# A change to a kernel

A Trainium2 kernel in raw Bass. Each change is traced through the code before it is run; then its result is given, and at the end why.

## The inputs

From the reference program:

~~~python
D_MODEL = 1024
BATCH = 1
SEQ = 512
DEPTH = 1
CTX_LEN = 256
GRID_W = 64
RET_HEADS = 8
RET_DK = 64
RET_DV = 64
QK_WIDTH = RET_HEADS * RET_DK
RET_WIDTH = RET_HEADS * RET_DV
RET_CHUNK = 128
ROPE_PAIRS_PER_AXIS = RET_DK // 4
ROPE_BASE = 10000.0
FNET_GROUPS = 4
FNET_GROUP_DIM = 128
FNET_WIDTH = FNET_GROUPS * FNET_GROUP_DIM
MIX_WIDTH = RET_WIDTH + FNET_WIDTH
Q_OFF = 0
K_OFF = Q_OFF + QK_WIDTH
V_OFF = K_OFF + QK_WIDTH
G_OFF = V_OFF + RET_WIDTH
F_OFF = G_OFF + RET_WIDTH
IN_WIDTH = F_OFF + FNET_WIDTH
PEER_HEADS = 8
PEER_D_KEY = 256
PEER_N_KEYS = 128
PEER_N_EXPERTS = PEER_N_KEYS * PEER_N_KEYS
PEER_TOPK = 16
PEER_BLOCK = 128
N_MOD = 6
EPS = 1e-6
kernel_name = 'hybrid_retention_fnet_peer_dit_layer'
_drawn_inputs = setup_inputs
def setup_inputs(seed: int = 0) -> dict:
    key = jax.random.key(seed)
    ks = jax.random.split(key, 24)
    f32 = jnp.float32
    def nrm(k, shape, scale):
        return jax.random.normal(k, shape, f32) * scale
    def gain(k, shape):
        return 1.0 + 0.05 * jax.random.normal(k, shape, f32)
    base_decay = -(5.0 + jnp.arange(RET_HEADS, dtype=f32)) * np.float32(np.log(2.0))
    return {
        'x': nrm(ks[0], (BATCH, SEQ, D_MODEL), 1.0),
        'c': nrm(ks[1], (BATCH, D_MODEL), 1.0),
        'ctx': nrm(ks[2], (BATCH, CTX_LEN, D_MODEL), 1.0),
        'c_ctx': nrm(ks[3], (D_MODEL,), 1.0),
        'w_ada': nrm(ks[4], (DEPTH, D_MODEL, N_MOD * D_MODEL), 0.5 * D_MODEL ** -0.5),
        'b_ada': nrm(ks[5], (DEPTH, N_MOD * D_MODEL), 0.01),
        'norm_pre_mix': gain(ks[6], (DEPTH, D_MODEL)),
        'norm_post_mix': gain(ks[7], (DEPTH, D_MODEL)),
        'w_in': nrm(ks[8], (DEPTH, D_MODEL, IN_WIDTH), D_MODEL ** -0.5),
        'ret_decay_fwd': base_decay[None, :] + nrm(ks[9], (DEPTH, RET_HEADS), 0.05),
        'ret_decay_bwd': base_decay[None, :] + nrm(ks[10], (DEPTH, RET_HEADS), 0.05),
        'ret_norm_gain': gain(ks[11], (DEPTH, RET_WIDTH)),
        'w_out': nrm(ks[12], (DEPTH, MIX_WIDTH, D_MODEL), MIX_WIDTH ** -0.5),
        'norm_pre_ffn': gain(ks[13], (DEPTH, D_MODEL)),
        'norm_post_ffn': gain(ks[14], (DEPTH, D_MODEL)),
        'peer_w_query': nrm(ks[15], (DEPTH, D_MODEL, PEER_HEADS * PEER_D_KEY), D_MODEL ** -0.5),
        'peer_sub_keys_1': nrm(ks[16], (DEPTH, PEER_N_KEYS, PEER_D_KEY // 2), (PEER_D_KEY // 2) ** -0.5),
        'peer_sub_keys_2': nrm(ks[17], (DEPTH, PEER_N_KEYS, PEER_D_KEY // 2), (PEER_D_KEY // 2) ** -0.5),
        'peer_u': nrm(ks[18], (DEPTH, PEER_N_EXPERTS, D_MODEL), D_MODEL ** -0.5),
        'peer_v': nrm(ks[19], (DEPTH, PEER_N_EXPERTS, D_MODEL), D_MODEL ** -0.5),
    }
def setup_inputs(seed=0):
    import zlib
    import numpy as np
    out = dict(_drawn_inputs(seed))
    spreads = {}
    factors = {'norm_post_ffn': 3.984}
    for name, (base, spread) in spreads.items():
        noise = np.random.default_rng([zlib.crc32(name.encode()), seed]).standard_normal(out[name].shape)
        drawn = base * np.exp(spread * noise) if base else spread * noise
        out[name] = jnp.asarray(drawn.astype(out[name].dtype))
    for name, factor in factors.items():
        out[name] = (out[name] * factor).astype(out[name].dtype)
    return out
~~~

## The kernel

This version passes the check below. Parts that the changes do not touch are left out, as marked.

~~~python
from contextlib import ExitStack
import math
import numpy as np
import concourse.bass as bass
from concourse import mybir
F32 = mybir.dt.float32
F32R = mybir.dt.float32r
U32 = mybir.dt.uint32
F16 = mybir.dt.float16
ALU = mybir.AluOpType
ACT = mybir.ActivationFunctionType
AX = mybir.AxisListType.X
P = 128
D = 1024
KC = D // P
N = 512
TB = N // P
NCTX = 256
CB = NCTX // P
GRID_W = 64
HEADS = 8
# ... lines 22 to 29 left out
PICKS = PH * TOPK
KEYS = 128
EB = 128
# ... lines 33 to 42 stand in the diff
X_BANKS = (2, 3, 4, 5, 6, 7, 2, 3)
X_EARLY = 6
ACT_COLUMNS = (2, 4, 6)
# ... lines 46 to 67 left out
G_EARLY = 9
# ... lines 69 to 99 left out
def gathers_at():
# ... lines 101 to 103 left out
    first = []
# ... lines 105 to 109 left out
C_C, C_BADA, C_NPM, C_NPF, C_POST, C_RET, C_DECP, C_DECH, C_END = 0, 16, 64, 72, 80, 96, 100, 108, 124
ROPE_KINDS = 6
# ... lines 112 to 117 left out
def plan_units():
    units = []
    for piece in (1, 2, 4, 0, 3):
        units += [("in", piece * W512, j) for j in range(4)]
# ... lines 122 to 128 stand in the diff
    es = ExitStack()
    with es:
        def sem(name):
            return es.enter_context(nc.semaphore(name))
        base = 16896
        K = 1024
        rA = base
        rC = rA + 32 * K
        rH = rC + 16 * K
        rD = rH + 8 * K
        rE = rD + 16 * K
        rJ = rE + 32 * K
        rF = rJ + 16 * K
        rG = rF + 16 * K
        rB = rG + 16 * K
        rI = rB + 16 * K
        rS = rI + 16 * K
        small_at = [rS]
        def at(name, offset, shape, dt=F32):
            return nc.alloc_sbuf_tensor_at(name, [P] + shape, dt, offset=offset)
        def small(name, shape, dt=F32):
            size = 4 * int(np.prod(shape))
            t = at(name, small_at[0], shape, dt)
            small_at[0] += -(-size // 64) * 64
            assert small_at[0] <= 229344
            return t
        hT_hi = at("hT_hi", rA, [KC, N], F32R)
        hT_lo = at("hT_lo", rA + 16 * K, [KC, N], F32R)
        q_dec = at("q_dec", rF, [2, 2, N])
        dec_rows = at("dec_rows", rJ + 12 * K, [PAIRS, 2, P])
        ck_w = [at("ck_w_fwd", rB + 12 * K, [CB, W512]), at("ck_w_bwd", rJ + 8 * K, [CB, W512])]
        k_w = [at("k_w_fwd", rB, [TB - 1, W512]), at("k_w_bwd", rB + 6 * K, [TB - 1, W512])]
        state = [at("state_fwd", rE + 16 * K, [TB, PAIRS, P]), at("state_bwd", rE + 24 * K, [TB, PAIRS, P])]
        xs = at("xs", rC, [TB, D])
        tab_raw = at("tab_raw", rC, [T_END])
# ... lines 164 to 177 stand in the diff
        cxT = at("cxT", rB + 8 * K, [KC, NCTX])
        gate = at("gate", rH, [TB, W512])
        gg_mix = at("gg_mix", rA + 24 * K, [D])
        gg_last = at("gg_last", rH + 4 * K, [D])
        raw = at("raw", rD, [RAW, D])
# ... lines 183 to 185 left out
        rows = [at(f"rows{i}", row_at[i], [D]) for i in range(G_EARLY)]
# ... lines 187 to 195 left out
        cx = at("cx", rJ + 8 * K, [CB, D])
# ... lines 197 to 211 left out
        cT_hi = at("cT_hi", rB, [KC, NCTX], F32R)
        cT_lo = at("cT_lo", rB + 8 * K, [KC, NCTX], F32R)
# ... lines 214 to 237 left out
        grp_w = at("grp_w", rF + 24 * K, [BUFS, CHUNKS, GRP, CHUNK])
        x2_back = at("x2_back", rI, [TB, D])
        fin = at("fin", rA, [TB, D])
        fin_sq = at("fin_sq", rD, [D])
        colp = small("colp", [C_END])
# ... lines 243 to 256 stand in the diff
        lg = small("lg", [24])
        lgt = small("lgt", [6, 24])
        ck_pos = small("ck_pos", [2, CB])
        ck_dec = small("ck_dec", [2, CB, HEADS])
        delta = small("delta", [P])
# ... lines 262 to 269 left out
        low_bits = small("low_bits", [1], U32)
        cp = small("cp", [PICKS], U32)
        sm = small("sm", [TB * PH])
        ids = small("ids", [PICKS], U32)
        sp_w = small("sp_w", [PICKS])
# ... lines 275 to 299 stand in the diff
        xn_done = sem("xn_done")
        tr_done, full_done, full_hi, full_lo = sem("tr_done"), sem("full_done"), sem("full_hi"), sem("full_lo")
        proj_taken, f_rest, rope_step = sem("proj_taken"), sem("f_rest"), sem("rope_step")
        turned = sem("turned")
        dft_r, dft_l = sem("dft_r"), sem("dft_l")
        qk_tr, qk_taken = sem("qk_tr"), sem("qk_taken")
        dft1_done, y_r, y_l, dft2_done, four_r, four_l = (
            sem("dft1_done"), sem("y_r"), sem("y_l"), sem("dft2_done"), sem("four_r"), sem("four_l"))
# ... lines 308 to 341 left out
        def unit_src(n):
            kind, c0, j = units[n]
            src = dram_k[kind].rearrange("(c p) n -> p c n", p=P)
# ... lines 345 to 371 left out
        def _(sp):
            def load_unit(n):
# ... lines 374 to 384 stand in the diff
                    sp.wait_ge(dft2_done, GROUPS)
                    sp.dma_start(x2[:], x.rearrange("(b p) d -> p b d", p=P)).then_inc(x_again, 16)
                if n == RAW:
                    sp.dma_start(rope_sb[:], rope).then_inc(tail_in, 16)
                    sp.dma_start(keys_sb[:], keys).then_inc(tail_in, 16)
                load_unit(n)
            sp.wait_ge(xn_done, 10)
            sp.dma_start(x2_dram.rearrange("(b p) d -> p b d", p=P), x2[:]).then_inc(x2_out, 16)
            def load_u(b):
                if b >= U_RING:
                    sp.wait_ge(u_lo, b - U_RING + 1)
# ... lines 396 to 443 left out
        def _(pool):
# ... lines 445 to 465 left out
            pool.memset(row_start[:, 0:1], 0.0).then_inc(iotas, 1)
            for i0, i1, at0, width in ((1, 4, 16, 8), (4, 8, 40, 4), (8, 16, 56, 1)):
# ... lines 468 to 475 stand in the diff
                pool.dma_start(part_w[u % PART_RING][:], w_ada[kc * P:(kc + 1) * P, (2 + g) * D:(3 + g) * D],
                               ).then_inc(part_in[u % PART_RING], 16)
# ... lines 478 to 480 left out
            def rest(b):
                pool.wait_ge(u_hi, b + 1)
                pool.tensor_tensor(ws_lo[b % 2][:], blk_raw[b % U_RING][:], ws_hi[b % 2][:].bitcast(F32),
                                   ALU.subtract).then_inc(u_lo, 1)
# ... lines 485 to 503 left out
        def _(act):
            act.dma_start(colp[:], cols).then_inc(cols_in, 16)
            act.dma_start(ident[:], ident_in).then_inc(ident_ld, 16)
            act.wait_ge(cols_in, 16)
# ... lines 508 to 560 stand in the diff
                    act.wait_ge(*unit_used(s - 2))
                elif s >= SPLIT:
                    act.wait_ge(*unit_used(s - SPLIT))
                act.activation(ws_hi[slot(s)][:], raw[:, n % RAW, :], ACT.Copy).then_inc(split_hi, 1)
            def take_piece(p):
# ... lines 566 to 568 left out
                for tb in (2, 3, 0, 1) if p == 2 else range(TB):
                    src = ps[:, x_banks[p][tb], :]
                    dst = [k_sb[:, tb, :], v_sb[:, tb, :], (low if tb < 2 else up_hi)[:, tb % 2, :], q_sb[:, tb, :]][p]
                    act.activation(dst, src, ACT.Copy).then_inc(proj_taken, 1)
                for cb in range(CB if p < 2 else 0):
# ... lines 574 to 597 stand in the diff
                    act.activation(lgt[:, 0, :], colp[:, C_DECP:C_END], ACT.Exp).then_inc(lg_act, 1)
                if p == 1:
# ... lines 600 to 602 left out
                    act.activation(tab_hi[:], tab_raw[:], ACT.Copy).then_inc(dft_r, 1)
                if p == 3:
# ... lines 605 to 609 left out
                    act.wait_ge(part_done, parts)
# ... lines 611 to 625 left out
            def round_y(g):
                for t in range(2):
# ... lines 628 to 630 left out
                    act.activation(y_hi[:, g % 2, t, 0:FT], ps[:, 2 * g + t, 0:FT], ACT.Copy).then_inc(y_r, 1)
            def round_four(g):
                act.wait_ge(dft2_done, g + 1)
                act.activation(four_hi[:, g, 0:HALF], ps[:, 2 * g, 0:HALF], ACT.Copy)
                act.activation(four_hi[:, g, HALF:N], ps[:, 2 * g, N - 1:HALF - 1:-1], ACT.Copy).then_inc(four_r, 1)
# ... lines 636 to 638 left out
            round_y(2)
            round_four(1)
# ... lines 641 to 647 stand in the diff
                act.activation(ret_sq[:, c2 % 2, :], ps[:, 2 * c2 + 1, :], ACT.Square).then_inc(rsq_done, 1)
            def root_ret(c2):
                act.wait_ge(rms_done, c2 + 1)
                act.activation(ret_rs[:, c2, :], ret_rs[:, c2, :], ACT.Sqrt).then_inc(rrt_done, 1)
            def round_ret(c2):
                act.wait_ge(mixr_done, c2 + 1)
                act.activation(ret_hi[:, c2, :], mix_r[:, c2, :], ACT.Copy).then_inc(ret_r, 1)
            def take_gain(i):
                act.wait_ge(gg_sum, i + 1)
                act.activation((gg_last if i // 2 else gg_mix)[:, i % 2 * 512:i % 2 * 512 + 512], ps[:, GAIN_BANKS[i], :],
# ... lines 658 to 672 stand in the diff
            round_ret(0)
            round_ret(1)
            round_unit(23)
# ... lines 676 to 680 left out
            def square_y(tb, h):
# ... lines 682 to 684 left out
                act.activation(junk2[:, 0, 0:512], ps[:, 2 * tb + h, :], ACT.Square,
                               accum_out=ss[:, 2 * tb + h:2 * tb + h + 1]).then_inc(ysq_done, 1)
# ... lines 687 to 689 left out
            def square_x(tb):
                for h in range(2):
# ... lines 692 to 694 left out
                    act.activation(junk2[:, 1, 0:512], x2[:, tb, h * 512:h * 512 + 512], ACT.Square,
                                   accum_out=ss[:, 8 + 2 * tb + h:9 + 2 * tb + h]).then_inc(xsq_done, 1)
            def root_x(tb):
                act.wait_ge(xms_done, tb + 1)
                act.activation(rs[:, 4 + tb:5 + tb], rs[:, 4 + tb:5 + tb], ACT.Sqrt, scale=1.0 / D).then_inc(xrt_done, 1)
            for tb in range(TB):
# ... lines 701 to 703 left out
                if tb >= 2:
                    round_unit(26 + tb)
                square_x(tb)
                root_x(tb)
            take_gain(2)
            take_gain(3)
            round_unit(30)
            for m in range(KC):
                if m in ACT_COLUMNS:
                    act.wait_ge(tr_done, 2 * KC + m + 1)
                    for dst in (full2[:, m, :], hT_hi[:, m, :]):
                        last = act.activation(dst, ps[:, X_BANKS[m], :], ACT.Identity, bias=mod2[:, 1, m:m + 1],
                                              scale=mod2_a[:, m:m + 1])
                    last.then_inc(full_hi, 1)
                else:
                    act.wait_ge(full_done, full_count(m))
                    act.activation(hT_hi[:, m, :], full2[:, m, :], ACT.Copy).then_inc(full_hi, 1)
            def take_q(m):
# ... lines 722 to 724 left out
                act.activation(q_t[:, m % 2, :], ps[:, Q_BANKS[m % 2], :], ACT.Copy).then_inc(q_taken, 1)
# ... lines 726 to 756 left out
            def take_w(q):
# ... lines 758 to 761 left out
                for r in range(2):
                    t0 = TOK_STEP * k + 4 * r
                    src = ps[:, 2 + r, :].rearrange("p (t b) -> p b t", t=4)
# ... lines 765 to 800 left out
            for b in range(EB):
# ... lines 802 to 806 left out
                if b % GRP == 0 and b // GRP + BUFS - 1 < GROUPS_V:
                    if b // GRP + BUFS - 1 == GROUPS_V - 1:
                        for half in range(2):
                            act.wait_ge(g_out[half], 16 * (EB // 2))
                    load_group(b // GRP + BUFS - 1)
            act.wait_ge(v_lo, EB)
            for i, tb in enumerate(FIN_ORDER):
                for h in range(2):
# ... lines 815 to 819 left out
                    act.activation(fin_sq[:, 0:512], ps[:, 2 * tb + h, :], ACT.Square,
                                   accum_out=ss[:, 2 * tb + h:2 * tb + h + 1]).then_inc(ysq_done, 1)
                act.wait_ge(yms_done, TB + i + 1)
# ... lines 823 to 840 stand in the diff
                dve.reciprocal(rs[:, first:first + count], rs[:, first:first + count]).then_inc(rs_done, 1)
                dve.wait_ge(rs_done, i + 1)
# ... lines 843 to 908 stand in the diff
                    dve.wait_ge(part_in[u % PART_RING], 16 * (u // PART_RING + 1))
                    if kc == 0:
                        dve.tensor_scalar(part_acc[g][:], part_w[u % PART_RING][:], csil[:, kc, 0:1], None,
                                          ALU.mult).then_inc(part_done, 1)
                    else:
# ... lines 914 to 926 stand in the diff
                    s = tb % 2
                    src = t[:, tb, :].rearrange("p (h a r) -> p h a r", h=HEADS, a=2)
# ... lines 929 to 936 left out
                    for a in range(2):
                        dve.tensor_tensor(one[:, :, a, :], src[:, :, a, :], table(0), ALU.mult).then_inc(rope_step, 1)
# ... lines 939 to 1169 left out
            for tb in range(TB):
# ... lines 1171 to 1176 left out
                dve.reciprocal(rs[:, tb:tb + 1], rs[:, tb:tb + 1]).then_inc(yrs_done, 1)
                dve.wait_ge(yrs_done, tb + 1)
                dve.wait_ge(y_scaled, 2 * tb + 2)
                for h in range(2):
                    part = slice(h * 512, h * 512 + 512)
                    dve.scalar_tensor_tensor(x2[:, tb, part], out_tmp[:, tb, part], rs[:, tb:tb + 1], x2[:, tb, part],
                                             ALU.mult, ALU.add).then_inc(x2_done, 1)
                if tb >= 2:
                    rest_unit(26 + tb)
                sum_x(tb)
            scaled_x(TB - 1)
            for m in range(KC + 1):
                if m < KC and m not in ACT_COLUMNS:
                    dve.wait_ge(tr_done, 2 * KC + m + 1)
                    dve.tensor_scalar(full2[:, m, :], ps[:, X_BANKS[m], :], mod2_a[:, m:m + 1], mod2[:, 1, m:m + 1],
                                      ALU.mult, ALU.add).then_inc(full_done, 1)
                if m == 3:
                    rest_unit(30)
                if m:
                    rest_of(hT_lo[:, m - 1, :], full2[:, m - 1, :], hT_hi[:, m - 1, :], 2 * KC + m - 1)
# ... lines 1197 to 1239 left out
            def search(tb, k, between):
                if tb not in TOP_ORDER[0:2]:
                    best_keys((tb,), (k,), [(h, a) for h in range(PH) for a in range(2)], between)
                first, second = tv[k][:, 0, :, :], tv[k][:, 1, :, :]
# ... lines 1244 to 1385 left out
            for i, tb in enumerate(FIN_ORDER):
# ... lines 1387 to 1400 left out
                for h in range(2):
                    part = slice(h * 512, h * 512 + 512)
                    dve.scalar_tensor_tensor(fin[:, tb, part], fin[:, tb, part], rs[:, tb:tb + 1], x2_back[:, tb, part],
                                             ALU.mult, ALU.add).then_inc(fin_done, 1)
        @block.tensor
        def _(pe):
            def split_mm(o, lh, ll, rh, rl, start, stop):
                pe.matmul(o, lh, rh, start=start, stop=False, skip_group_check=True)
                pe.matmul(o, lh, rl, start=False, stop=False, skip_group_check=True)
                return pe.matmul(o, ll, rh, start=False, stop=stop, skip_group_check=True)
# ... lines 1411 to 1472 stand in the diff
                return hi, lo
            def transpose_pair(m):
                if m >= 4:
                    pe.wait_ge(qk_taken, m - 3)
                for tb in range(TB):
                    src = (k_sb if m < 4 else q_sb)[:, tb, (m % 4) * P:(m % 4 + 1) * P]
                    last = pe.transpose(ps[:, m % 4, tb * P:(tb + 1) * P], src, ident[:])
                last.then_inc(qk_tr, 1)
            def sum_parts(first, last):
                if first == 0:
                    pe.wait_ge(part_done, parts)
# ... lines 1484 to 1518 left out
            for p in range(n_proj):
                for j in range(4):
                    s = 4 * p + j
                    pe.wait_ge(split_lo, s + 1)
                    if p == 4 and j in (1, 2):
                        states(j - 1)
# ... lines 1525 to 1538 stand in the diff
                        if p == 4 and j == 0 and r == 0:
                            pe.wait_ge(mod2_step, 1)
# ... lines 1541 to 1564 left out
            def dft1(g):
                col = slice(g * P, (g + 1) * P)
                for t in range(2):
                    bank = 2 * g + t
# ... lines 1569 to 1614 left out
            def outputs(c2):
                bank = ps[:, 2 * c2 + 1, :]
                pe.wait_ge(qd_done, 2 * c2 + 2)
                pe.wait_ge(st_taken, 4 * TB)
                for d in range(2):
                    for c in range(TB):
                        tok = slice(c * P, (c + 1) * P)
                        pe.matmul(bank[:, tok], state[d][:, c if d == 0 else TB - 1 - c, c2, :],
                                  q_dec[:, c2 % 2, d, tok], start=d == 0 and c == 0, stop=False,
                                  skip_group_check=True)
# ... lines 1625 to 1663 left out
            def out_part(s, tb, start, stop):
                half, j = OUT_UNITS[s - 20]
                hi, lo = unit_k(s)
# ... lines 1667 to 1719 left out
            def query_part(m, kc):
                s = 28 + m
                hi = ws_hi[slot(s)][:].rearrange("p (c n) -> p c n", c=KC)
                lo = ws_lo[slot(s)][:].rearrange("p (c n) -> p c n", c=KC)
# ... lines 1724 to 1752 left out
            def products(b, p, free):
# ... lines 1754 to 1756 left out
                hi = ws_hi[p][:].rearrange("p (c n) -> p c n", c=KC)
                lo = ws_lo[p][:].rearrange("p (c n) -> p c n", c=KC)
# ... lines 1759 to 1828 left out
def tables():
    rows = N // GRID_W
# ... lines 1831 to 1838 left out
    rope = np.ascontiguousarray(kinds.reshape(TB, P, ROPE_KINDS, 32).transpose(1, 0, 2, 3))
# ... lines 1840 to 1846 left out
    small = np.concatenate([np.cos(a), -np.sin(a), np.sin(a)], axis=1) / 256.0
# ... lines 1848 to 1853 left out
    fourier = np.concatenate([big, small, perm[0], perm[1], odd], axis=1)
    return rope, np.ascontiguousarray(fourier.astype(f)), np.eye(P, dtype=f)
def layout(x, c, ctx, c_ctx, w_ada, b_ada, norm_pre_mix, norm_post_mix, w_in, ret_decay_fwd, ret_decay_bwd,
# ... lines 1857 to 1861 left out
    dec = np.stack([np.asarray(ret_decay_fwd)[0], np.asarray(ret_decay_bwd)[0]])
    dec_pairs = np.repeat(dec.reshape(2, PAIRS, 2).transpose(2, 0, 1).reshape(2, 2 * PAIRS), DH, axis=0)
    dec_heads = np.broadcast_to(dec.reshape(1, 2 * HEADS), (P, 2 * HEADS))
    cols = np.concatenate([cc, col(b_ada[0], 6 * KC), col(norm_pre_mix[0], KC), col(norm_pre_ffn[0], KC),
                           col(norm_post_mix[0], KC), col(norm_post_ffn[0], KC), col(ret_norm_gain[0], PAIRS), dec_pairs,
# ... lines 1867 to 1874 stand in the diff
def kernel(**inputs):
    import concourse.bacc as bacc
    from concourse.bass_utils import run_bass_kernel_spmd
    nc = bacc.Bacc("TRN2", target_bir_lowering=False, num_devices=1)
    arrays = {n: np.ascontiguousarray(a) for n, a in layout(**inputs).items()}
# ... lines 1880 to 1887 left out
~~~

## The check

Each version is built for the chip and then run in the instruction-level simulator with its race detector on. The run must end, and the outputs must be finite and agree with the reference within bounds. A version can fail by a data race, a semaphore race, a deadlock, NaN or inf, wrong values, a read of memory that it has not written, or a refusal by the build. The simulator fills memory that was never written with NaN and refuses most reads of bytes that still belong to an earlier tile. The race detector takes semaphore waits and drains, with what follows from them, as order. Queue order serves between TensorE's matmuls and transposes, except in the row-tile case below; on another engine it does not order a compute instruction's write after an earlier compute instruction's read, whatever the distance. It also counts as data races, when nothing orders them, two engines on one PSUM bank and 32-partition quadrant, reads included; two matmuls from different row tiles of one tiling mode into one bank and quadrant; and two Pool instructions in which different Q7 cores both read or both write the same 16 partitions, the cores being counted from each operand's start partition. A wait on an engine's compute instruction covers its earlier compute instructions. Most reads of SBUF or PSUM bytes last written under another tensor's name are refused, padding included.

## Change 1, to the kernel above

~~~diff
--- before.py
+++ after.py
@@ -33,10 +33,7 @@
 NEG = -3.0e38
 RAW = 4
 SPLIT = 4
-ADA_WHOLE = 2
-ADA_HALVES = 2
-WARM = 12
-KEEP = 2
+WARM = 9
 PART_RING = 4
 OUT_UNITS = ((0, 2), (0, 3), (1, 2), (1, 3), (0, 0), (0, 1), (1, 0), (1, 1))
 Q_BANKS = (0, 1)
@@ -122,7 +119,7 @@
     units += [("out", half * W512, j) for half, j in OUT_UNITS]
     units += [("q", c * P, 0) for c in range(2 * PH)]
     return units
-def build(nc, x, ctxt, cols, w_ada, w_in, w_out, w_q, keys, u_t, u_nat, v_nat, rope, fourier, ident_in,
+def build(nc, x, ctxt, cols, ada_mix, w_ada, w_in, w_out, w_q, keys, u_t, u_nat, v_nat, rope, fourier, ident_in,
           out, g_dram, w_dram, x2_dram):
     units = plan_units()
     n_units = len(units)
@@ -164,14 +161,10 @@
         tab_lo = at("tab_lo", rC, [T_END], F32R)
         tab_hi = at("tab_hi", rC + 8 * K, [T_END], F32R)
         x2 = at("x2", rC, [TB, D])
-        ada_w = [at(f"ada_w{k}", rE + 8 * K * k if k < 4 else rF + 8 * K * (k - 4), [2 * D]) for k in range(KC)]
-        ada_hi = [None] * ADA_WHOLE + [at(f"ada_hi{i + ADA_WHOLE}", (rA, rA + 8 * K, rB, rH, rJ, rA)[i], [2 * D], F32R)
-                                       for i in range(KC - ADA_WHOLE)]
-        ada_lo = [None] * ADA_WHOLE + [at(f"ada_lo{k}", rE + 8 * K * k if k < 4 else rF + 8 * K * (k - 4), [2 * D], F32R)
-                                       for k in range(ADA_WHOLE, KC)]
-        mod_rows = at("mod_rows", rI, [2 * D])
-        junk_x = at("junk_x", rA + 16 * K, [D])
-        part_w = [at(f"part_w{i}", (rJ + 8 * K, rJ + 12 * K, rI + 8 * K, rI + 12 * K)[i], [D]) for i in range(PART_RING)]
+        ada_at = (rF, rF + 8 * K, rG, rG + 8 * K, rJ, rI + 8 * K, rI, rH)
+        ada_w = [at(f"ada_w{kc}", ada_at[kc], [KC, 2, P]) for kc in range(KC)]
+        junk_x = at("junk_x", rA + 12 * K, [D])
+        part_w = [at(f"part_w{i}", (rI + 8 * K, rI + 12 * K, rJ + 8 * K, rJ + 12 * K)[i], [D]) for i in range(PART_RING)]
         part_acc = [at(f"part_acc{g}", (rH if g < 2 else rF) + 4 * K * (g % 2), [D]) for g in range(4)]
         diag = [at("diag0", rG + 8 * K, [D]), at("diag1", rB + 8 * K, [D])]
         xT = at("xT", rA + 16 * K, [KC, N])
@@ -243,14 +236,12 @@
         ident = small("ident", [P])
         rope_sb = small("rope_sb", [TB, ROPE_KINDS, 32])
         csil = small("csil", [KC, 4])
-        csil_r = small("csil_r", [KC, 4], F32R)
         ones = small("ones", [P])
         mod2 = small("mod2", [4, KC])
         mod2_a = small("mod2_a", [KC])
         keys_sb = small("keys_sb", [2, KEYS])
         mod_a = small("mod_a", [KC, 2])
         mod_b = small("mod_b", [2 * KC, 2])
-        mod_t = small("mod_t", [2 * KC, 2])
         ss = small("ss", [16])
         rs = small("rs", [8])
         blocks = small("blocks", [P])
@@ -275,25 +266,25 @@
         sp_act = small("sp_act", [PICKS])
         sp_coef = small("sp_coef", [PICKS])
         guard = small("guard", [1])
-        junk = at("junk", rJ + 4 * K, [D])
+        junk = at("junk", rA + 8 * K, [D])
         full2 = at("full2", rI, [KC, N])
         junk2 = at("junk2", rB, [2, D])
         ps = es.enter_context(nc.psum_tensor("ps", [P, 8, 512], F32))
         y_banks = ps[:].rearrange("p (t h) n -> p t (h n)", h=2)
         wide = y_banks[:, TB - 1, :]
+        ada_sums = ps[:, 7, NCTX:NCTX + 4 * KC].rearrange("p (c s t) -> p c s t", s=2, t=2)
         eq = ps[:, 2:6, :].rearrange("p b n -> p (b n)").rearrange("p (h k a) -> p h k a", h=PH, k=TOPK)
-        cols_in, ident_ld, x_in, cx_in = sem("cols_in"), sem("ident_ld"), sem("x_in"), sem("cx_in")
+        cols_in, ident_ld, cx_in = sem("cols_in"), sem("ident_ld"), sem("cx_in")
+        x_in = [sem(f"x_in{tb}") for tb in range(TB)]
         tail_in, dft_in, x_again = sem("tail_in"), sem("dft_in"), sem("x_again")
         ada_in = [sem(f"ada_in{k}") for k in range(KC)]
         part_in = [sem(f"part_in{i}") for i in range(PART_RING)]
         raw_in = [sem(f"raw_in{i}") for i in range(RAW)]
-        ada_r, ada_l = sem("ada_r"), sem("ada_l")
         ada_used, split_hi, split_lo, split_used = (
             sem("ada_used"), sem("split_hi"), sem("split_lo"), sem("split_used"))
         iotas, silu_done, lg_step = sem("iotas"), sem("silu_done"), sem("lg_step")
-        ada_done, rows_out, modc_done, part_done = sem("ada_done"), sem("rows_out"), sem("modc_done"), sem("part_done")
+        part_done = sem("part_done")
         mod2_sum, mod2_step, diag_done, gg_sum = sem("mod2_sum"), sem("mod2_step"), sem("diag_done"), sem("gg_sum")
-        xt_taken, ct_taken = sem("xt_taken"), sem("ct_taken")
         lg_act = sem("lg_act")
         mod_step = sem("mod_step")
         sq_done, ms_done, rt_done, rs_done = sem("sq_done"), sem("ms_done"), sem("rt_done"), sem("rs_done")
@@ -374,11 +365,19 @@
                 if n >= RAW:
                     sp.wait_ge(split_lo, n - RAW + 1)
                 sp.dma_start(unit_dst(n), unit_src(n)).then_inc(raw_in[n % RAW], 16)
-            sp.dma_start(xs[:], x.rearrange("(b p) d -> p b d", p=P)).then_inc(x_in, 16)
+            def load_ada(kc):
+                sp.dma_start(ada_w[kc][:], ada_mix[kc:kc + 1, :, :].rearrange("a p n -> p (a n)")).then_inc(ada_in[kc], 16)
+            for tb in range(TB):
+                sp.dma_start(xs[:, tb, :], x[tb * P:(tb + 1) * P, :]).then_inc(x_in[tb], 16)
+            load_ada(0)
+            load_unit(0)
             sp.dma_start(cx[:], ctxt.rearrange("(b p) d -> p b d", p=P)).then_inc(cx_in, 16)
-            for kc in range(KC):
-                sp.dma_start(ada_w[kc][:], w_ada[kc * P:(kc + 1) * P, 0:2 * D]).then_inc(ada_in[kc], 16)
-            for n in range(n_units):
+            for j in range(1, RAW):
+                load_ada(2 * j - 1)
+                load_ada(2 * j)
+                load_unit(j)
+            load_ada(KC - 1)
+            for n in range(RAW, n_units):
                 if n == 8:
                     sp.dma_start(tab_raw[:], fourier).then_inc(dft_in, 16)
                 if n == 20 + RAW:
@@ -468,8 +467,10 @@
                 pool.iota(row_start[:, i0:i1], [[width, i1 - i0]], base=at0, channel_multiplier=0,
                           allow_small_or_imprecise_dtypes=True).then_inc(iotas, 1)
             pool.iota(low_bits[:], [[0, 1]], base=15, channel_multiplier=0).then_inc(iotas, 1)
-            pool.wait_ge(tr_done, 2 * KC)
+            pool.wait_ge(ada_used, 6)
             for u in range(parts):
+                if u == 2:
+                    pool.wait_ge(tr_done, 2 * KC)
                 if u >= PART_RING:
                     pool.wait_ge(part_done, u - PART_RING + 1)
                 g, kc = divmod(u, KC)
@@ -508,53 +509,23 @@
             act.wait_ge(iotas, 1)
             act.activation(csil[:, :, 0:2], colp[:, C_C:C_BADA].rearrange("p (c t) -> p c t", t=2),
                            ACT.Silu).then_inc(silu_done, 1)
-            act.wait_ge(silu_done, 1)
-            act.activation(csil_r[:, :, 0:2], csil[:, :, 0:2], ACT.Copy).then_inc(silu_done, 1)
-            def squares(srcs, first):
-                for m, (src, bank) in enumerate(srcs):
-                    if first + m:
-                        act.wait_ge(sq_done, first + m)
-                    act.activation(junk[:], src, ACT.Square, accum_out=ss[:, bank:bank + 1]).then_inc(sq_done, 1)
             act.activation(guard[:], csil[:, 0, 2:3], ACT.Sqrt)
-            act.wait_ge(x_in, 16)
-            squares([(xs[:, tb, :], tb) for tb in range(2)], 0)
+            def square(src, bank, done):
+                if done:
+                    act.wait_ge(sq_done, done)
+                act.activation(junk[:], src, ACT.Square, accum_out=ss[:, bank:bank + 1]).then_inc(sq_done, 1)
+            act.wait_ge(x_in[0], 16)
+            square(xs[:, 0, :], 0, 0)
+            act.wait_ge(x_in[2], 16)
+            square(xs[:, 2, :], 2, 1)
             act.wait_ge(ms_done, 3)
             act.activation(rs[:, 0:TB], ss[:, 0:TB], ACT.Sqrt).then_inc(rt_done, 1)
-            act.wait_ge(cx_in, 16)
-            squares([(cx[:, tb, :], TB + tb) for tb in range(CB)], 2)
-            act.wait_ge(ms_done, 4)
-            act.activation(rs[:, TB:TB + CB], ss[:, TB:TB + CB], ACT.Sqrt).then_inc(rt_done, 1)
             def round_full(src, dst, m):
                 act.wait_ge(full_done, m + 1)
                 act.activation(dst, src, ACT.Copy).then_inc(full_hi, 1)
-            def take_x(kc):
-                act.wait_ge(tr_done, 2 * kc + 1)
-                act.activation(xT[:, kc, :], ps[:, 4 + 2 * kc % 4, :], ACT.Copy).then_inc(xt_taken, 1)
-            def round_ada(kc, cols=slice(0, 2 * D)):
-                act.wait_ge(ada_in[kc], 16)
-                if kc == KC - 1:
-                    act.wait_ge(ada_used, ADA_WHOLE + 1)
-                act.activation(ada_hi[kc][:, cols], ada_w[kc][:, cols], ACT.Copy).then_inc(ada_r, 1)
-            take_x(0)
-            take_x(1)
-            round_ada(2)
-            take_x(2)
-            take_x(3)
-            round_ada(3)
-            round_ada(4)
-            take_x(4)
-            take_x(5)
-            round_ada(5)
-            round_ada(6)
-            take_x(6)
-            take_x(7)
-            for half in range(ADA_HALVES):
-                round_ada(KC - 1, slice(half * D, half * D + D))
             def round_unit(n):
                 s = n
                 raw_ready(act, n)
-                if s < SPLIT:
-                    act.wait_ge(ada_used, s + 1)
                 if 20 <= s < 20 + SPLIT:
                     act.wait_ge(ret_done, 2 if s == 20 else PAIRS)
                 elif s in (18, 19):
@@ -574,24 +545,31 @@
                     src = ps[:, c_banks[p][cb], :]
                     act.activation([ck_sb, cv_sb][p][:, cb, :], src, ACT.Copy,
                                    scale=[DH ** -0.5, 1.0][p]).then_inc(proj_taken, 1)
+            def round_column(kc, context):
+                if context:
+                    round_full(cxT[:, kc, :], cT_hi[:, kc, :], 2 * kc + 1)
+                else:
+                    round_full(xT[:, kc, :], hT_hi[:, kc, :], 2 * kc)
             round_unit(0)
-            act.wait_ge(ada_used, KC)
-            act.activation(mod_rows[0:4, 0:D], ps[0:4, 0:2, :].rearrange("p a n -> p (a n)"),
-                           ACT.Copy).then_inc(rows_out, 1)
-            act.wait_ge(ada_done, 1)
-            act.activation(mod_rows[0:4, D:3 * 512], ps[0:4, 2, :], ACT.Copy).then_inc(rows_out, 1)
+            round_column(0, False)
+            act.wait_ge(cx_in, 16)
+            square(cx[:, 0, :], TB, 2)
+            act.wait_ge(ms_done, 5)
+            act.activation(rs[:, TB:TB + CB], ss[:, TB:TB + CB], ACT.Sqrt).then_inc(rt_done, 1)
+            for kc in range(KC):
+                round_column(kc, True)
+                if kc + 1 < KC:
+                    round_column(kc + 1, False)
+                if kc % 2 == 0 and kc < KC - 2:
+                    round_unit(kc // 2 + 1)
             for p in range(n_proj):
                 for j in range(4):
                     if p == n_proj - 1 and j == 2:
                         act.wait_ge(expo_done, HEADS)
                         act.activation(mask[:], mask[:], ACT.Exp).then_inc(mask_done, 1)
                         take_piece(p - 1)
-                    if p or j:
+                    if p:
                         round_unit(4 * p + j)
-                    if p == 0:
-                        for kc in range(2 * j, 2 * j + 2):
-                            round_full(xT[:, kc, :], hT_hi[:, kc, :], 2 * kc)
-                            round_full(cxT[:, kc, :], cT_hi[:, kc, :], 2 * kc + 1)
                 if 0 < p < n_proj - 1:
                     take_piece(p - 1)
                 if p == 0:
@@ -641,7 +619,7 @@
             round_y(3)
             round_four(2)
             round_four(3)
-            def square(c2):
+            def square_ret(c2):
                 act.wait_ge(ret_done, c2 + 1)
                 if c2 >= 2:
                     act.wait_ge(rsum_done, c2 - 1)
@@ -658,15 +636,15 @@
                                ACT.Copy).then_inc(gg_step, 1)
             act.wait_ge(dft1_done, 8)
             take_gain(0)
-            square(0)
+            square_ret(0)
             root_ret(0)
-            square(1)
+            square_ret(1)
             round_unit(20)
             root_ret(1)
-            square(2)
+            square_ret(2)
             take_gain(1)
             root_ret(2)
-            square(3)
+            square_ret(3)
             round_unit(21)
             round_unit(22)
             root_ret(3)
@@ -823,18 +801,15 @@
                 act.activation(rs[:, tb:tb + 1], rs[:, tb:tb + 1], ACT.Sqrt, scale=1.0 / D).then_inc(yrt_done, 1)
         @block.vector
         def _(dve):
-            dve.wait_ge(silu_done, 2)
-            dve.tensor_tensor(csil_r[:, :, 2:4], csil[:, :, 0:2], csil_r[:, :, 0:2].bitcast(F32),
-                              ALU.subtract).then_inc(silu_done, 1)
-            dve.wait_ge(x_in, 16)
-            for tb in (2, 3):
-                if tb == 3:
-                    dve.wait_ge(ms_done, 1)
-                dve.tensor_tensor_reduce(junk_x[:], xs[:, tb, :], xs[:, tb, :], 1.0, 0.0, ALU.mult, ALU.add,
-                                         ss[:, tb:tb + 1]).then_inc(ms_done, 1)
-            def scaled(i, t, first, count):
-                dve.wait_ge(sq_done, 2 * i + 2)
-                dve.wait_ge(ms_done, 2 + i)
+            dve.wait_ge(silu_done, 1)
+            def square(src, bank, done):
+                if done:
+                    dve.wait_ge(ms_done, done)
+                dve.tensor_tensor_reduce(junk_x[:], src, src, 1.0, 0.0, ALU.mult, ALU.add,
+                                         ss[:, bank:bank + 1]).then_inc(ms_done, 1)
+            def scaled(i, t, first, count, by_act, by_dve):
+                dve.wait_ge(sq_done, by_act)
+                dve.wait_ge(ms_done, by_dve)
                 dve.tensor_scalar(ss[:, first:first + count], ss[:, first:first + count], 1.0 / D, EPS, ALU.mult,
                                   ALU.add).then_inc(ms_done, 1)
                 dve.wait_ge(rt_done, i + 1)
@@ -843,66 +818,40 @@
                 for tb in range(count):
                     dve.tensor_scalar(t[:, tb, :], t[:, tb, :], rs[:, first + tb:first + tb + 1], None,
                                       ALU.mult).then_inc(xn_done, 1)
-            scaled(0, xs, 0, TB)
-            scaled(1, cx, TB, CB)
+            dve.wait_ge(x_in[1], 16)
+            square(xs[:, 1, :], 1, 0)
+            dve.wait_ge(x_in[3], 16)
+            square(xs[:, 3, :], 3, 1)
+            scaled(0, xs, 0, TB, 2, 2)
             steps = [0]
             def lgs(ins):
                 steps[0] += 1
                 ins.then_inc(lg_step, 1)
                 dve.wait_ge(lg_step, steps[0])
-            def modulation(bank, bada, gain):
-                rows = ps[:, bank, 0:8 * KC].rearrange("p (c t) -> p c t", t=4)
-                bias = colp[:, bada:bada + 2 * KC].unsqueeze(2).broadcast_to([P, 2 * KC, 2])
-                dve.tensor_tensor(mod_t[:], rows[:, :, 0:2], bias, ALU.add).then_inc(mod_step, 1)
-                dve.wait_ge(mod_step, 1)
-                dve.tensor_tensor(mod_b[:], rows[:, :, 2:4], mod_t[:], ALU.add).then_inc(mod_step, 1)
-                dve.wait_ge(mod_step, 2)
-                dve.scalar_tensor_tensor(mod_a[:], mod_b[:, KC:2 * KC, :], 1.0,
-                                         colp[:, gain:gain + KC].unsqueeze(2).broadcast_to([P, KC, 2]),
-                                         ALU.add, ALU.mult).then_inc(mod_step, 1)
-                dve.wait_ge(mod_step, 3)
-            def take_context(kc):
-                dve.wait_ge(tr_done, 2 * kc + 2)
-                dve.tensor_copy(cxT[:, kc, :], ps[:, 4 + (2 * kc + 1) % 4, 0:NCTX]).then_inc(ct_taken, 1)
-            def rest_ada(kc, half=0, cols=slice(0, 2 * D)):
-                dve.wait_ge(ada_r, kc - ADA_WHOLE + 1 + half)
-                dve.tensor_tensor(ada_lo[kc][:, cols], ada_w[kc][:, cols], ada_hi[kc][:, cols].bitcast(F32),
-                                  ALU.subtract).then_inc(ada_l, 1)
-            for kc in range(4):
-                take_context(kc)
-            rest_ada(2)
-            rest_ada(3)
-            take_context(4)
-            take_context(5)
-            for kc in range(4, KC - 1):
-                rest_ada(kc)
-            for half in range(ADA_HALVES):
-                rest_ada(KC - 1, half, slice(half * D, half * D + D))
-            take_context(6)
-            take_context(7)
-            dve.wait_ge(ada_done, 1)
-            dve.wait_ge(rows_out, 1)
-            dve.tensor_copy(mod_rows[0:4, 3 * 512:2 * D], ps[0:4, 3, :]).then_inc(rows_out, 1)
             def rest_unit(n):
                 dve.wait_ge(split_hi, n + 1)
                 dve.tensor_tensor(ws_lo[slot(n)][:], raw[:, n % RAW, :], ws_hi[slot(n)][:].bitcast(F32),
                                   ALU.subtract).then_inc(split_lo, 1)
-            rest_unit(0)
-            dve.wait_ge(modc_done, 1)
-            modulation(4, C_BADA, C_NPM)
+            def modulation(kc):
+                dve.wait_ge(ada_used, kc + 1)
+                dve.tensor_tensor(mod_b[:, kc::KC, :], ada_sums[:, kc, :, :],
+                                  colp[:, C_BADA + kc:C_BADA + 2 * KC:KC].unsqueeze(2).broadcast_to([P, 2, 2]),
+                                  ALU.add).then_inc(mod_step, 1)
+                dve.wait_ge(mod_step, 2 * kc + 1)
+                dve.tensor_scalar(mod_a[:, kc, :], mod_b[:, KC + kc, :], 1.0, colp[:, C_NPM + kc:C_NPM + kc + 1], ALU.add,
+                                  ALU.mult).then_inc(mod_step, 1)
+                dve.wait_ge(mod_step, 2 * kc + 2)
+            def modulated(kc, context):
+                t, src = ((xT, ps[:, 6, :]), (cxT, ps[:, 7, 0:NCTX]))[context]
+                dve.wait_ge(tr_done, 2 * kc + context + 1)
+                dve.tensor_scalar(t[:, kc, :], src, mod_a[:, kc, context:context + 1], mod_b[:, kc, context:context + 1],
+                                  ALU.mult, ALU.add).then_inc(full_done, 1)
             def rest_of(dst, src, hi, m):
                 dve.wait_ge(full_hi, m + 1)
                 dve.tensor_tensor(dst, src, hi.bitcast(F32), ALU.subtract).then_inc(full_lo, 1)
-            def modulated(kc):
-                for m, t in ((2 * kc, xT), (2 * kc + 1, cxT)):
-                    if kc == 0:
-                        dve.wait_ge(xt_taken, KC)
-                        dve.wait_ge(ct_taken, KC)
-                    dve.tensor_scalar(t[:, kc, :], t[:, kc, :], mod_a[:, kc, m % 2:m % 2 + 1],
-                                      mod_b[:, kc, m % 2:m % 2 + 1], ALU.mult, ALU.add).then_inc(full_done, 1)
-            def modulated_rest(kc):
-                for m, t, hi, lo in ((2 * kc, xT, hT_hi, hT_lo), (2 * kc + 1, cxT, cT_hi, cT_lo)):
-                    rest_of(lo[:, kc, :], t[:, kc, :], hi[:, kc, :], m)
+            def modulated_rest(kc, context):
+                t, hi, lo = ((xT, hT_hi, hT_lo), (cxT, cT_hi, cT_lo))[context]
+                rest_of(lo[:, kc, :], t[:, kc, :], hi[:, kc, :], 2 * kc + context)
             def add_parts(i):
                 for u in part_group(i):
                     g, kc = divmod(u, KC)
@@ -914,13 +863,22 @@
                         dve.wait_ge(part_done, u)
                         dve.scalar_tensor_tensor(part_acc[g][:], part_w[u % PART_RING][:], csil[:, kc, 0:1],
                                                  part_acc[g][:], ALU.mult, ALU.add).then_inc(part_done, 1)
-            for j in range(4):
-                modulated(2 * j)
-                modulated_rest(2 * j)
-                modulated(2 * j + 1)
-                modulated_rest(2 * j + 1)
-                if j < 3:
-                    rest_unit(j + 1)
+            modulation(0)
+            modulated(0, 0)
+            rest_unit(0)
+            modulated_rest(0, 0)
+            dve.wait_ge(cx_in, 16)
+            square(cx[:, 1, :], TB + 1, 3)
+            scaled(1, cx, TB, CB, 3, 4)
+            for kc in range(KC):
+                modulated(kc, 1)
+                modulated_rest(kc, 1)
+                if kc + 1 < KC:
+                    modulation(kc + 1)
+                    modulated(kc + 1, 0)
+                    modulated_rest(kc + 1, 0)
+                if kc % 2 == 0 and kc < KC - 2:
+                    rest_unit(kc // 2 + 1)
             rsteps = [0]
             def rope(t, kind, tbs):
                 for tb in tbs:
@@ -1411,62 +1369,28 @@
             def keep_busy(count):
                 for _ in range(count):
                     pe.matmul(ps[:, 7, :], ones[:], ones[:, 0:1].broadcast_to([P, 512]), start=True, stop=True)
-            def ada_chunk(kc):
+            def ada_products(kc):
                 pe.wait_ge(ada_in[kc], 16)
-                for n in range(4):
-                    last = pe.matmul(ps[0:4, n, :], csil[:, kc, :], ada_w[kc][:, n * 512:(n + 1) * 512],
-                                     start=kc == 0, stop=False, skip_group_check=True)
+                for s in range(2):
+                    for k in range(KC):
+                        last = pe.matmul(ada_sums[:, kc, s, :], ada_w[kc][:, k, s, :], csil[:, k, 0:2], start=k == 0,
+                                         stop=k == KC - 1, skip_group_check=True)
                 last.then_inc(ada_used, 1)
-            def ada_split(kc):
-                halves = ADA_HALVES if kc == KC - 1 else 1
-                for half in range(halves):
-                    cols = range(half * 4 // halves, (half + 1) * 4 // halves)
-                    pe.wait_ge(ada_r, kc - ADA_WHOLE + 1 + half)
-                    for n in cols:
-                        pe.matmul(ps[0:4, n, :], csil_r[:, kc, :], ada_hi[kc][:, n * 512:(n + 1) * 512], start=False,
-                                  stop=False, skip_group_check=True)
-                    pe.wait_ge(ada_l, kc - ADA_WHOLE + 1 + half)
-                    for n in cols:
-                        last = pe.matmul(ps[0:4, n, :], csil_r[:, kc, :], ada_lo[kc][:, n * 512:(n + 1) * 512],
-                                         start=False, stop=kc == KC - 1, skip_group_check=True)
-                    if half < halves - 1:
-                        last.then_inc(ada_used, 1)
-                last.then_inc(ada_used if kc < KC - 1 else ada_done, 1)
-            def transposed(kc):
-                for m in (2 * kc, 2 * kc + 1):
-                    if m < 2:
-                        pe.wait_ge(xn_done, (TB, TB + CB)[m])
-                    if m >= 4:
-                        pe.wait_ge(ct_taken if m % 2 else xt_taken, kc - 1)
-                    for tb in range(CB if m % 2 else TB):
-                        src = (cx if m % 2 else xs)[:, tb, kc * P:(kc + 1) * P]
-                        last = pe.transpose(ps[:, 4 + m % 4, tb * P:(tb + 1) * P], src, ident[:])
-                    last.then_inc(tr_done, 1)
+            def transposed(kc, context):
+                if kc:
+                    pe.wait_ge(full_done, 2 * kc - 1 + context)
+                else:
+                    pe.wait_ge(xn_done, (TB, TB + CB)[context])
+                for tb in range(CB if context else TB):
+                    src = (cx if context else xs)[:, tb, kc * P:(kc + 1) * P]
+                    last = pe.transpose(ps[:, 6 + context, tb * P:(tb + 1) * P], src, ident[:])
+                last.then_inc(tr_done, 1)
             pe.wait_ge(iotas, 2)
             keep_busy(WARM)
             pe.wait_ge(silu_done, 1)
-            ada_chunk(0)
+            ada_products(0)
             pe.wait_ge(ident_ld, 16)
-            for kc in range(4):
-                transposed(kc)
-            ada_chunk(1)
-            transposed(4)
-            transposed(5)
-            pe.wait_ge(silu_done, 3)
-            ada_split(2)
-            ada_split(3)
-            transposed(6)
-            transposed(7)
-            for kc in range(4, KC):
-                ada_split(kc)
-            pe.wait_ge(xt_taken, KC - 1)
-            for ch in range(2 * KC):
-                if ch % KC == 0:
-                    pe.wait_ge(rows_out, 1 if ch == 0 else 3)
-                last = pe.transpose(ps[:, 4, 4 * ch:4 * ch + 4], mod_rows[0:4, ch * P:(ch + 1) * P], ident[0:4, 0:4])
-            last.then_inc(modc_done, 1)
-            pe.wait_ge(ct_taken, KC)
-            keep_busy(KEEP)
+            transposed(0, 0)
             def unit_k(s):
                 hi = ws_hi[slot(s)][:].rearrange("p (c n) -> p c n", c=2)
                 lo = ws_lo[slot(s)][:].rearrange("p (c n) -> p c n", c=2)
@@ -1525,14 +1449,27 @@
                     hi, lo = unit_k(s)
                     rows_of = [(hT_hi, hT_lo, tb, x_banks[p][tb]) for tb in range(TB)]
                     rows_of += [(cT_hi, cT_lo, cb, c_banks[p][cb]) for cb in range(len(c_banks[p]))]
-                    for kk in range(2 if p == 0 else 0):
-                        kc = 2 * j + kk
-                        for r, (th, tl, tb, bank) in enumerate(rows_of):
-                            if r in (0, TB):
-                                pe.wait_ge(full_lo, 2 * kc + 1 + r // TB)
-                            last = split_mm(ps[:, bank, :], th[:, kc, tb * P:(tb + 1) * P],
-                                            tl[:, kc, tb * P:(tb + 1) * P], hi[:, kk, :], lo[:, kk, :], kc == 0,
-                                            kc == KC - 1)
+                    def row_product(kc, r):
+                        th, tl, tb, bank = rows_of[r]
+                        return split_mm(ps[:, bank, :], th[:, kc, tb * P:(tb + 1) * P], tl[:, kc, tb * P:(tb + 1) * P],
+                                        hi[:, kc % 2, :], lo[:, kc % 2, :], kc == 0, kc == KC - 1)
+                    for kc in range(2 * j, 2 * j + 2) if p == 0 else ():
+                        if kc:
+                            transposed(kc, 1)
+                            if kc + 1 < KC:
+                                transposed(kc + 1, 0)
+                        pe.wait_ge(full_lo, 2 * kc + 1)
+                        for r in range(TB):
+                            if kc and r == 2 and kc + 1 < KC:
+                                ada_products(kc + 1)
+                            row_product(kc, r)
+                        if kc == 0:
+                            transposed(1, 0)
+                            ada_products(1)
+                            transposed(0, 1)
+                        pe.wait_ge(full_lo, 2 * kc + 2)
+                        for r in range(TB, TB + CB):
+                            last = row_product(kc, r)
                     for r, (th, tl, tb, bank) in enumerate(rows_of if p else ()):
                         if j == 0 and bank_free[p][r]:
                             pe.wait_ge(proj_taken, bank_free[p][r])
@@ -1867,8 +1804,10 @@
                            dec_heads], axis=1)
     keys = np.stack([np.asarray(peer_sub_keys_1)[0].T, np.asarray(peer_sub_keys_2)[0].T], axis=1)
     u_t = np.asarray(peer_u)[0].reshape(EB, P, KC, P).transpose(0, 3, 2, 1).reshape(EB, P, D)
+    ada = np.asarray(w_ada)[0]
+    ada_mix = ada[:, 0:2 * D].reshape(KC, P, 2, KC, P).transpose(3, 1, 0, 2, 4).reshape(KC, P, 2 * D)
     rope, fourier, ident = tables()
-    return {"x": np.asarray(x)[0], "ctxt": np.asarray(ctx)[0], "cols": cols, "w_ada": np.asarray(w_ada)[0],
+    return {"x": np.asarray(x)[0], "ctxt": np.asarray(ctx)[0], "cols": cols, "ada_mix": ada_mix, "w_ada": ada,
             "w_in": np.asarray(w_in)[0], "w_out": np.asarray(w_out)[0],
             "w_q": np.asarray(peer_w_query)[0], "keys": keys, "u_t": u_t, "u_nat": np.asarray(peer_u)[0], "v_nat": np.asarray(peer_v)[0],
             "rope": rope, "fourier": fourier, "ident_in": ident}
~~~

### Trace

1. The diff, hunk by hunk.
 - Constants: ADA_WHOLE, ADA_HALVES and KEEP go; WARM falls from 12 to 9.
 - `build` and `layout` gain `ada_mix`, eight slabs of [128, 2048].
 - SBUF: the `ada_hi`/`ada_lo` rounding and `mod_rows` go; eight `ada_w` tiles of 8 KiB sit in rF, rG, rJ, rI and rH; `junk`, `junk_x` and `part_w` move; `csil_r` and `mod_t` go.
 - PSUM: `ada_sums` is bank 7, columns 256 to 287.
 - Semaphores: `x_in` becomes four; `ada_r`, `ada_l`, `ada_done`, `rows_out`, `modc_done`, `xt_taken` and `ct_taken` go.
 - SP: loads are reordered.
 - Pool: waits `ada_used` 6, then `tr_done` 16 at u = 2.
 - ACT: squares of x blocks 0 and 2 and cx block 0; `round_column` per kc and side; `square` renamed `square_ret`.
 - DVE: squares of the other blocks; `modulation(kc)` and `modulated(kc, context)` read PSUM directly.
 - PE: `ada_products`, `transposed(kc, context)` into bank 6 (x) or bank 7 columns 0 to 255 (context), interleaved with piece 0.

2. The `ada_mix` layout. `reshape(KC, P, 2, KC, P).transpose(3, 1, 0, 2, 4)` gives [output chunk, row in chunk, k, s, column]. `ada_w[kc][:, k, s, :]` is therefore input chunk k, side s, output chunk kc, 128 by 128. With `csil[:, k, 0:2]` moving, the result is 128 partitions by 2. `mod_b[:, kc::KC, :]` picks kc and KC+kc, and the bias slice `C_BADA + kc : C_BADA + 2*KC : KC` picks the same two. The values agree.

3. Accumulation in bank 7. Each group has start at k = 0 and stop at k = 7, and nothing else is issued between. A later start clears only the bits, per the Trainium skill's PSUM page, so finished sums stay. `keep_busy` wrote the bank earlier on the same queue. This closes.

4. Square counts. ACT: `sq_done` 1 and 2 for x blocks 0 and 2, 3 for cx block 0. DVE: `ms_done` 1 and 2 for x blocks 1 and 3, then 3 from `scaled(0)`, 4 for cx block 1, 5 from `scaled(1)`. ACT waits 3 and 5; `scaled(1, ..., 3, 4)` waits 3 and 4. These agree.

5. `full_done` counts. DVE issues (0,0), (0,1), (1,0), (1,1), ..., so side c of kc gets count 2kc+c+1. ACT's `round_full(..., 2*kc + context)` waits m+1, the same number, and its order is also (0,0), (0,1), (1,0). `rest_of` follows the same order. This closes.

6. `tr_done` counts, by hand. The reader is `dve.wait_ge(tr_done, 2 * kc + context + 1)`. PE issues `transposed(0, 0)`, count 1. At j = 0, kc = 0 it runs the four row products, then:
 - `transposed(1, 0)`, count 2;
 - `ada_products(1)`;
 - `transposed(0, 1)`, count 3.
At kc = 1: `transposed(1, 1)` is 4 and `transposed(2, 0)` is 5; at kc = 2, 6 and 7; at kc = 7 only (7,1), count 16. From (1,1) on, the counts match the formula: (1,1) wants 4, (2,0) wants 5. The first two swapped entries do not match: (0,1) wants 2 and really is 3, while (1,0) wants 3 and really is 2.

7. Does another wait cover `modulated(0, 1)`? It needs `tr_done` 2, which `transposed(1, 0)` supplies from bank 6. Before it on DVE come `cx_in`, the cx square and `scaled(1, cx, TB, CB, 3, 4)`, whose sixth `xn_done` releases PE's `transposed(0, 1)` (`pe.wait_ge(xn_done, TB + CB)`). So the same event frees both the PE write of bank 7 columns 0 to 255 and, if count 2 is already there, the DVE read of the same columns. If PE is later, DVE passes at count 2 while `ada_products(1)` and then `transposed(0, 1)` still lie ahead in bank 7. No printed wait orders the read after the transposes: DVE waits on `full_done` or `full_lo` nowhere here, and `ada_used` 2 is waited only in `modulation(1)`, later. The read of `ps[:, 7, 0:NCTX]` is unordered with its producer, on every schedule.

8. Would the stale read end differently? Bank 7 holds finite `keep_busy` data, so this is not an unwritten read. `cxT` column 0 would carry wrong numbers, but the unordered PE write and DVE read of the same bytes are what a race detector meets at that point. The PSUM page likewise asks for a guard by bank and quadrant.

9. A second place in bank 7: can `modulation(1)` read `ada_sums` while `transposed(1, 1)` writes? PE reaches kc = 1 after `full_lo` 2, then `transposed(1, 1)` waits `full_done` 2*1-1+1 = 2, given by `modulated(0, 1)`. DVE runs `modulation(1)` only after `modulated_rest(0, 1)`, the instruction that gives `full_lo` 2. Nothing makes PE wait for `mod_step` 3. So PE's write of columns 0 to 255 and DVE's read of columns 258 and up are unordered on the same bank in all four quadrants. kc = 2 repeats it: `full_done` 4 precedes `modulation(2)`. Different columns do not help under the bank rule.

10. The `ada_products(kc + 1)` at r = 2 comes after `full_lo` 2kc+1, which follows `modulation(kc)` and `modulated(kc, 0)`; the preceding context read gave `full_done` 2kc, waited by `transposed(kc, 1)`. But `transposed(kc, 1)` has just filled bank 7, and `modulated(kc, 1)` on DVE may be reading it as `ada_products(kc + 1)` writes: DVE needs only `tr_done` 2kc+2, already given. This too is unordered.

11. Deadlock check: `transposed(0, 1)` needs `xn_done` 6, which needs `sq_done` 3 after ACT's `round_column(0, False)`, which needs `full_done` 1. DVE reaches that after `modulation(0)`, whose `ada_used` 1 comes before any of it. No cycle is seen, and Pool's `ada_used` 6 is reached in the loop.

12. Weighing: the early `tr_done` threshold in step 7 comes first and holds on every schedule; steps 9 and 10 add unordered accesses by two engines to bank 7. The layout and the other counts hold. The forecast is a data race on PSUM bank 7 between TensorE and VectorE.

Verdict before the run: it fails with a data race (chance of passing: 4 in 100).

### Result

The version failed with a data race.

~~~text
PsumBankConflict: PSUM bank conflict (core 0): DVE READ(ps) and the earlier PE WRITE(ps) both use PSUM bank 7, partitions 0-31, and nothing orders them: the earlier instruction is PE instruction #55 and engine DVE is only synchronized with PE instructions through #45.
Prior Instruction I-8018 :  PE Matmult out=[dt.float32@ps_set+3846:[[4096, 128], [1, 2]]] in=[dt.float32@csil_175_set+4:[[32, 128], [1, 2]], dt.float32@ada_w1_65_set+384:[[2048, 128], [1, 128]]] start_tensor_calc=False stop_tensor_calc=False tile_size=(128, 128) tile_position=(0, 0) 
Current Instruction I-4488 : DVE TensorScalarPtr wait:S[tr_done]>=2 out=[dt.float32@cxT_84_set:[[2048, 128], [1, 256]]] in=[dt.float32@ps_set+3584:[[4096, 128], [1, 256]], dt.float32@mod_a_180_set+1:[[16, 128], [1, 1]], dt.float32@mod_b_181_set+1:[[32, 128], [1, 1]]] op0=AluOpType.mult reverse0=False op1=AluOpType.add reverse1=False apply_transpose=False is_tensor_scalar_addr=False is_scalar_tensor_tensor=False is_tensor_tensor_scan=False negate_second_output=False  update:S[full_done]++1
~~~

## Trying a fix

Step 7: `modulated(0, 1)` passes `tr_done` 2, posted by `transposed(1, 0)` (PE #45), against #55, tenth matmul of `ada_products(1)`. The context transpose must post 2. Steps 9 and 10 need bank 7 guards: `full_done` 2kc+1 before `transposed(kc, 1)`, 2kc+2 before `ada_products(kc + 1)`.

~~~diff
--- before.py
+++ after.py
@@ -1379,5 +1379,5 @@
             def transposed(kc, context):
                 if kc:
-                    pe.wait_ge(full_done, 2 * kc - 1 + context)
+                    pe.wait_ge(full_done, 2 * kc - 1 + 2 * context)
                 else:
                     pe.wait_ge(xn_done, (TB, TB + CB)[context])
@@ -1462,10 +1462,11 @@
                         for r in range(TB):
                             if kc and r == 2 and kc + 1 < KC:
+                                pe.wait_ge(full_done, 2 * kc + 2)
                                 ada_products(kc + 1)
                             row_product(kc, r)
                         if kc == 0:
-                            transposed(1, 0)
                             ada_products(1)
                             transposed(0, 1)
+                            transposed(1, 0)
                         pe.wait_ge(full_lo, 2 * kc + 2)
                         for r in range(TB, TB + CB):
~~~

Transposes now post `tr_done` in the order VectorE counts them, and each TensorE write of bank 7 follows the last VectorE read. `full_done` 2kc+1 needs only `transposed(kc, 0)` and `ada_products(kc)`; 2kc+2 needs `transposed(kc, 1)`. All are issued earlier, so no cycle appears. `full_lo` 16 closes bank 7 before piece 1. The remaining risk is a hidden fault in moved SBUF tiles or left-out lines. Chance of passing: 85 in 100.

The patched version failed with a data race.

~~~text
RaceCondition: Single-core race (core 0)
WRITE(tab_raw_60) without proper synchronization with prior op READ(xs_59) which is PE instruction #232, but this WRITE is only synchronized with PE instructions through #217. The current op is SDMA packets on HWDGE queue of SP (qSPDynamicHW) engines 0,1,2,3,4,5,6,7,8,9,10,11,12,13,14,15 (#23 on engine 0).
Prior Instruction I-8225 :  PE Matmult wait:S[full_done]>=11 out=[dt.float32@ps_set+3072:[[4096, 128], [1, 128]]] in=[dt.float32@ident_173_set:[[128, 128], [1, 128]], dt.float32@xs_59_set+768:[[4096, 128], [1, 128]]] start_tensor_calc=True stop_tensor_calc=True is_transpose=True tile_size=(128, 128) tile_position=(0, 0) 
[cut]
~~~

### A second try, on top of the first

The first fault is gone; another that it hid now shows. SP writes `tab_raw` over `xs` at rC. At n == 8 only unit 7's `split_lo` 4 stands before it, from `rest_unit(3)`, which follows `modulation(5)`. That covers PE through #217, the last matmul of `ada_products(5)`. #232 is the first transpose of `transposed(6, 0)`: it waits `full_done` 11 and reads `xs` column 768. The change interleaved the transposes with piece 0, so splitting four units no longer implies they are over. The load must wait for the last reader of `xs`, `transposed(7, 0)`. Counts run (kc, 1) = 2kc+2 and (kc, 0) = 2kc+1, so that is `tr_done` 15. A wait at the load itself leaves the other unit loads alone. The Pool loads over `cx` already wait `tr_done` 16.

~~~diff
--- before.py
+++ after.py
@@ -380,4 +380,5 @@
             for n in range(RAW, n_units):
                 if n == 8:
+                    sp.wait_ge(tr_done, 2 * KC - 1)
                     sp.dma_start(tab_raw[:], fourier).then_inc(dft_in, 16)
                 if n == 20 + RAW:
~~~

`tr_done` 15 puts the load after every PE read of `xs`, and PE's own waits cover the earlier squares and scaling. No cycle: `transposed(7, 0)` needs only units 0 to 3 and the eight `ada_w` slabs, all issued by SP before this wait. `tab_hi` and `tab_lo` likely inherit the order through `dft_in`. What could still fail is another reused region, such as rJ under the reordered `part_w`. Chance of passing: 80 in 100.

The patched version passed the check.

The run confirms the patched version as a whole, not on a chip; the waits for steps 9 and 10 were not tested alone. It is a cure. It gives up the early issue of `transposed(1, 0)` and some overlap around `ada_products(kc + 1)` and the table load. Two forecasts err: "needs only `transposed(kc, 0)` and `ada_products(kc)`" omits earlier splits, and "the eight `ada_w` slabs" should be seven, plus `xs` and `cx`. "likely inherit the order" rests on left-out lines.

## Why change 1 failed

Two rules decide the case.

The first is the check's: two engines on one PSUM bank and quadrant need an order between them. The Trainium skill's PSUM page makes such a collision a hardware error with wrong read data, so a chip is harmed as well; the early read would also take stale columns (not run). In the kernel before the change, `transposed` issued m in counting order, so the same formula in `tr_done` held.

The second is the ordinary one for reused memory: a DMA that writes bytes under a new name must come after their last reader. A chip would be exposed to it too, since a load that lands early would put table data under the transposes (not run). Before the change no wait on `tr_done` was needed at the `tab_raw` load. `rest_unit(0)` followed `take_context(7)` on DVE, which waits `tr_done` 16, so every `split_lo` count already implied that all transposes were over.

The trace in hindsight. Steps 6 and 7 decided the first run: the swapped counts 2 and 3, with `ada_products(1)` named as still ahead in bank 7.

Step 9 is false where it says "columns 258 and up": `modulation(1)` reads `ada_sums[:, 1, :, :]`, columns 260 to 263. Its race stands by the code, as does step 10's; neither is in a message (not run). The patched version has neither: `transposed(kc, 1)` for kc of 1 and up waits `full_done` 2kc + 1, after `modulation(kc)`, and `ada_products(kc + 1)` inside the row products waits `full_done` 2kc + 2, after `modulated(kc, 1)`.

Step 8 is off where it takes "the same bytes" for what the detector meets: the reported write is to columns 262 and 263 and the read covers columns 0 to 255, so the two share only the bank and its partitions.

The trace missed the second fault. Step 1 lists the reordered SP loads and the interleaved transposes, but no step asks what still holds the `tab_raw` load back from `xs`. No step rested on left-out lines.

To carry over. When a change reorders the producers of one counting semaphore, list the increments in issue order and match each waiter's threshold to the producer it needs. Where sums and transposes share a PSUM bank, check that any two accesses by different engines to one bank and quadrant are ordered, whichever comes first. When reads of a buffer move later, find each write that reuses its bytes and check that what orders it still covers the last read.
